# A change to a kernel

A Trainium2 kernel in raw Bass. Each change is traced through the code before it is run; then its result is given, and at the end why.

## The inputs

From the reference program:

~~~python
D_MODEL = 1024
BATCH = 1
SEQ = 1024
DEPTH = 1
SSM_GROUP = 16
SSM_STATE = 64
SSM_WIDTH = D_MODEL // 2
SSM_GROUPS = SSM_WIDTH // SSM_GROUP
HEAD_DIM = 64
ATTN_PATTERNS = ((128, 1), (512, 4), (2048, 16))
N_PATTERNS = len(ATTN_PATTERNS)
HEADS_PER_PATTERN = (D_MODEL // 2) // HEAD_DIM
N_ATTN_HEADS = N_PATTERNS * HEADS_PER_PATTERN
ATTN_WIDTH = N_ATTN_HEADS * HEAD_DIM
ATTN_OUT = HEADS_PER_PATTERN * HEAD_DIM
BLOCK = 128
N_IN = SSM_WIDTH + 3 * ATTN_WIDTH + 2 * D_MODEL
D_FF = 2816
CONV_WIDTH = 3
EPS = 1e-6
kernel_name = "hybrid_s5_dilated_attn_convffn"
_drawn_inputs = setup_inputs
def setup_inputs(seed: int = 0) -> dict:
    key = jax.random.key(seed)
    ks = jax.random.split(key, 24)
    f32 = jnp.float32
    def nrm(k, shape, scale):
        return jax.random.normal(k, shape, f32) * scale
    gp = (DEPTH, SSM_GROUPS, SSM_STATE)
    return {
        'x': nrm(ks[0], (BATCH, SEQ, D_MODEL), 1.0),
        'norm_mix_g': 1.0 + nrm(ks[1], (DEPTH, D_MODEL), 0.02),
        'w_in': nrm(ks[2], (DEPTH, D_MODEL, N_IN), D_MODEL ** -0.5),
        'ssm_lambda_re': -0.5 * jnp.exp(nrm(ks[3], gp, 0.05)),
        'ssm_lambda_im': jnp.broadcast_to(jnp.pi * jnp.arange(SSM_STATE, dtype=f32), gp) + nrm(ks[4], gp, 0.01),
        'ssm_log_dt': jax.random.uniform(ks[5], (DEPTH, SSM_GROUPS), f32, math.log(1e-3), math.log(1e-1)),
        'ssm_b_re': nrm(ks[6], (DEPTH, SSM_GROUPS, SSM_STATE, SSM_GROUP), (2 * SSM_GROUP) ** -0.5),
        'ssm_b_im': nrm(ks[7], (DEPTH, SSM_GROUPS, SSM_STATE, SSM_GROUP), (2 * SSM_GROUP) ** -0.5),
        'ssm_c_re': nrm(ks[8], (DEPTH, SSM_GROUPS, SSM_GROUP, SSM_STATE), SSM_STATE ** -0.5),
        'ssm_c_im': nrm(ks[9], (DEPTH, SSM_GROUPS, SSM_GROUP, SSM_STATE), SSM_STATE ** -0.5),
        'ssm_d': nrm(ks[10], (DEPTH, SSM_WIDTH), 1.0),
        'glu_w_val': nrm(ks[11], (DEPTH, SSM_WIDTH, D_MODEL), SSM_WIDTH ** -0.5),
        'glu_w_gate': nrm(ks[12], (DEPTH, SSM_WIDTH, D_MODEL), SSM_WIDTH ** -0.5),
        'q_norm_g': 1.0 + nrm(ks[13], (DEPTH, HEAD_DIM), 0.02),
        'k_norm_g': 1.0 + nrm(ks[14], (DEPTH, HEAD_DIM), 0.02),
        'w_attn_up': nrm(ks[15], (DEPTH, ATTN_OUT, D_MODEL), ATTN_OUT ** -0.5),
        'w_out': nrm(ks[16], (DEPTH, D_MODEL, D_MODEL), D_MODEL ** -0.5),
        'norm_ffn_g': 1.0 + nrm(ks[17], (DEPTH, D_MODEL), 0.02),
        'ffn_w_gate': nrm(ks[18], (DEPTH, D_MODEL, D_FF), D_MODEL ** -0.5),
        'ffn_w_up': nrm(ks[19], (DEPTH, D_MODEL, D_FF), D_MODEL ** -0.5),
        'ffn_conv_w': nrm(ks[20], (DEPTH, CONV_WIDTH, D_FF), CONV_WIDTH ** -0.5),
        'ffn_conv_b': nrm(ks[21], (DEPTH, D_FF), 0.01),
        'ffn_w_down': nrm(ks[22], (DEPTH, D_FF, D_MODEL), D_FF ** -0.5),
    }
def setup_inputs(seed=0):
    import zlib
    import numpy as np
    out = dict(_drawn_inputs(seed))
    spreads = {}
    factors = {'norm_mix_g': 6.747,
     'ssm_lambda_re': 8.0,
     'ssm_lambda_im': 2.804,
     'ssm_log_dt': 2.904,
     'ssm_b_re': 3.929,
     'ssm_b_im': 3.977,
     'ssm_c_re': 3.93,
     'ssm_c_im': 4.009,
     'q_norm_g': 8.0,
     'k_norm_g': 8.0,
     'norm_ffn_g': 3.701,
     'ffn_conv_b': 8.0}
    for name, (base, spread) in spreads.items():
        noise = np.random.default_rng([zlib.crc32(name.encode()), seed]).standard_normal(out[name].shape)
        drawn = base * np.exp(spread * noise) if base else spread * noise
        out[name] = __import__('jax').numpy.asarray(drawn.astype(out[name].dtype))
    for name, factor in factors.items():
        out[name] = (out[name] * factor).astype(out[name].dtype)
    return out
~~~

## The kernel

This version passes the check below. Parts that the changes do not touch are left out, as marked.

~~~python
from contextlib import ExitStack
import numpy as np
import concourse.bass as bass
from concourse import mybir
F32 = mybir.dt.float32
F32R = mybir.dt.float32r
ALU = mybir.AluOpType
ACT = mybir.ActivationFunctionType
P = 128
T = 1024
D = 1024
KC = D // P
HT = 512
DH = 64
HEADS = 8
HP = HEADS // 2
DIL = (1, 4, 16)
NPAT = len(DIL)
# ... lines 19 to 25 left out
CH = 8
NCH = T // CH
GB = 8
# ... lines 29 to 44 left out
B_ALOOP, B_AEND, B_U3 = 3, 33, 39
B_E1, B_E2, B_F, B_G, B_D, B_END = 40, 56, 72, 80, 84, 106
# ... lines 47 to 50 left out
        self.eng, self.sem, self.base, self.n = eng, sem, 0, 0
    def link(self, ins):
        self.n += 1
        ins.then_inc(self.sem, 1)
        self.eng.wait_ge(self.sem, self.base + self.n)
# ... lines 56 to 61 left out
def bass_hybrid_block(nc, xT, wblocks, wup, masks, consts, gmix, gffn, gqk, lam, bmat, cmat, dsk, cw, smallc, out):
    ctx = ExitStack()
    with ctx:
        def sem(name):
            return ctx.enter_context(nc.semaphore(name))
        def tensors(stack):
            return lambda name, shape, dt=F32: stack.enter_context(nc.sbuf_tensor(name, shape, dt))
        u_scr = nc.dram_tensor("u_scr", [SSM_W, T], F32).ap()
        y_scr = nc.dram_tensor("y_scr", [SSM_W, T], F32).ap()
        o_scr = nc.dram_tensor("o_scr", [HP, P, T], F32).ap()
# ... lines 72 to 77 stand in the diff
        ident, blk_ones, ones = cst_s[:, 0], cst_s[:, 1], cst_s[:, 2]
        small = sb("small", [P, 3])
        sgn, gns, epsc = small[:, 0:1], small[:, 1:2], small[:, 2:3]
# ... lines 81 to 91 left out
        sb = tensors(ctx)
# ... lines 93 to 99 left out
        sb = tensors(ctx)
# ... lines 101 to 112 left out
        sb = tensors(ctx)
# ... lines 114 to 116 left out
        sb = tensors(h_stack)
        hhi = sb("hhi", [P, KC, T], F32R)
        hlo = sb("hlo", [P, KC, T], F32R)
        with ExitStack() as s:
# ... lines 121 to 128 left out
            run_n = sb("run_n", [P, T])
            run_z = sb("run_z", [P, T])
            num = sb("num", [P, T])
            ab_h0 = sb("ab_h0", [P, 2, HT])
            t_num = sb("t_num", [P, 2, HT])
            t_z = sb("t_z", [P, HT])
# ... lines 135 to 137 left out
        with ExitStack() as s:
            sb = tensors(s)
            sb("over_a", [P, 9 * T + T + 2 * T + 4 * T + 4 * HT + HT])
            mask = [sb(f"mask{g}", [P, 2, 256]) for g in range(NPAT)]
# ... lines 142 to 152 stand in the diff
                pr = sb("pr", [P, 12, NGROUP])
                er = sb("er", [P, 9, NGROUP])
# ... lines 155 to 158 left out
            ab = (ab_h0, ab_h1)
# ... lines 160 to 224 left out
        with ExitStack() as s:
# ... lines 226 to 230 left out
            osb = sb("osb", [P, KC // 2, T])
            fhi = sb("fhi", [P, 2, T], F32R)
# ... lines 233 to 239 stand in the diff
        hi_done, lo_done = sem("hi_done"), sem("lo_done")
        groups = sem("groups")
        gm_in, gq_in, gqk_done, xadd_done, gpre = (sem(x) for x in ("gm_in", "gq_in", "gqk_done", "xadd_done", "gpre"))
        const_in, cst_in, small_in, lam_in, x_in = sem("const_in"), sem("cst_in"), sem("small_in"), sem("lam_in"), [sem(f"x_in{i}") for i in range(KC)]
        dve_c, act_c, pool_c, waits = sem("dve_c"), sem("act_c"), sem("pool_c"), sem("waits")
        xsq_done, rs_done, ssx_done = sem("xsq_done"), sem("rs_done"), sem("ssx_done")
        prep_a, prep_b = sem("prep_a"), sem("prep_b")
        rot_done, rt_out = sem("rot_done"), sem("rt_out")
        rq_done, rden_done = sem("rq_done"), sem("rden_done")
        pev, sq_done, ss_done, rn_done, nrm_done = (sem(x) for x in ("pev", "sq_done", "ss_done", "rn_done", "nrm_done"))
# ... lines 250 to 255 stand in the diff
        o_ready, pool_dma, u_out = sem("o_ready"), sem("pool_dma"), sem("u_out")
        o_in, osplit = [sem(f"o_in{i}") for i in range(HP - 1)], sem("osplit")
# ... lines 258 to 267 left out
        t2_done, kt_ev, ln_done = sem("t2_done"), sem("kt_ev"), sem("ln_done")
# ... lines 269 to 297 left out
        def half(ap, h):
            return ap[:, h * HT:(h + 1) * HT]
# ... lines 300 to 303 left out
        def natural(ap, g, h):
            dil = DIL[g]
            v = ap.rearrange("p (i r) -> p r i", r=dil)
            return half(ap, h).rearrange("p (r i) -> p r i", r=1) if dil == 1 else v[:, h * dil // 2:(h + 1) * dil // 2, :]
        def split2(ap, g):
            dil = DIL[g]
            return ap.rearrange("p (r i) -> p r i", r=1 if dil == 1 else dil // 2)
# ... lines 311 to 326 left out
        def _(sp_):
            def load(n, src, par, cols=1024, first=False):
                if not first:
                    sp_.wait_ge(lo_done, n - 1)
                sp_.dma_start(raw[par][:, 0:cols], src).then_inc(loaded[par], 16)
# ... lines 332 to 345 left out
            def load_bc(it):
                sp_.dma_start(b_in[:], bmat.rearrange("p a (b g) c -> b p a g c", g=GB)[it]).then_inc(bc_in, 16)
                sp_.dma_start(c_in[:], cmat.rearrange("p a (b g) c -> b p a g c", g=GB)[it]).then_inc(bc_in, 16)
            def load_uu(it):
                for n in range(CH):
                    sp_.dma_start(uu[GC * n:GC * (n + 1)],
                                  u_scr.rearrange("(b g c) (j k) -> j b c g k", g=GB, c=GC, k=NCH)[CH - 1 - n, it]).then_inc(u_in, 16)
            def load_rt(it):
# ... lines 354 to 369 stand in the diff
            save_u(HP - 1)
            sp_.wait_ge(u_out, 16 * HP + 1)
            load_uu(0)
            load(B_E1 + 2, wup[0], 0, HT)
# ... lines 374 to 380 left out
            sp_.wait_ge(o_ready, 2 * HP)
# ... lines 382 to 506 left out
        def _(pool):
            chain = Chain(pool, pool_c)
            def lo(n, par, cols=1024):
                pool.wait_ge(hi_done, n + 1)
                pool.tensor_tensor(wlo[par][:, 0:cols], raw[par][:, 0:cols], whi[par][:, 0:cols].bitcast(F32),
                                   ALU.subtract).then_inc(lo_done, 1)
# ... lines 513 to 537 left out
            def ssm_ratio():
# ... lines 539 to 546 left out
                link(tt(pr[:, 9], pr[:, 9], li, ALU.mult))
                link(tt(pr[:, 11], pr[:, 11], pr[:, 9], ALU.subtract))
                link(tt(pr[:, 11], pr[:, 11], pr[:, 3], ALU.mult))
# ... lines 550 to 556 stand in the diff
                    last = pool.tensor_scalar(dst[:].rearrange("p g n -> p n g"), src[:], f, None, ALU.mult)
                last.then_inc(prep_b, 1)
            def seeds(hp):
                pool.wait_ge(prep_b, 2)
# ... lines 561 to 570 left out
            def ublock(hp, n):
                rotations(16, NCH)
                pool.sem_inc(rot_done, 1)
            def tb_table(it):
# ... lines 575 to 581 left out
                pool.sem_inc(tb_done, 1)
            def c_table(it, dst, x, y, lo_, n, done):
# ... lines 584 to 589 left out
                pool.sem_inc(done, 1)
# ... lines 591 to 600 left out
            def first():
                pool.memset(rt0[:, :, 0, 0], 1.0)
                pool.memset(rt0[:, :, 1, 0], 0.0)
                pool.sem_inc(rt_out, 1)
# ... lines 605 to 618 left out
                qk_scale(0, 0, 0, 2)
                qk_scale(0, 0, 0, 3)
                ssm_signs()
            def rescale(ag, hp, h):
                nm = natural(num[:, :], ag, h)
                pool.wait_ge(ab_exp, hpc(hp, ag) + h + 1)
                chain.link(pool.tensor_tensor(nm, nm, split2(ab[h][:, 0, :], ag), ALU.mult))
            def weigh(a, ag, hp, h):
                nm = natural(num[:, :], ag, h)
                pool.wait_ge(d_read, 2 * a + h + 2)
                pool.tensor_tensor(nm, nm, split2(t_num[:, h, :], ag), ALU.add).then_inc(merged, 1)
            def normalise(ag, hp, h):
                nm = natural(num[:, :], ag, h)
                pool.wait_ge(merged, hpc(hp, ag) + h + 3)
                pool.wait_ge(rz_done, 2 * hp + h + 1)
                pool.tensor_tensor(nm, nm, natural(run_z[:, :], ag, h), ALU.mult).then_inc(o_ready, 1)
            def slot(n, g, b, a, ag, hp):
                par0 = {0: 0, 1: 1, 2: 0}.get(g)
                for j in range(12):
                    if n is not None and j % 4 == 0:
                        k = j // 4 + 1
# ... lines 640 to 662 stand in the diff
                    if n is None and j == 0:
                        lo(B_E1, 0)
                        pool.wait_ge(prep_b, 2)
                        tb_table(0)
                    if n is None and j == 4:
                        lo(B_E1 + 1, 1)
                        g_table(0)
                        gp_table(0)
            def hpc(hp, ag):
                return 4 * hp + 2 * (ag - 1)
            pool.sem_inc(merged, 2)
# ... lines 674 to 700 left out
            pool.sem_inc(z_done, 2)
            with pool.Fori(0, KC) as m:
# ... lines 703 to 706 left out
                for h in range(2):
# ... lines 708 to 710 left out
                    pool.tensor_tensor(half(zt[:, m, :], h), t2[:, h, :], half(zb2[:], h), ALU.add).then_inc(z_done, 1)
# ... lines 712 to 716 left out
            pool.sem_inc(acc_done, 1)
# ... lines 718 to 727 left out
            def rest(i, u, u_par):
                pool.wait_ge(hi_p, SLOTS * u + i)
                pool.tensor_tensor(piece[i][1], weights(u_par)[i], piece[i][0].bitcast(F32), ALU.subtract).then_inc(lo_p, 1)
# ... lines 731 to 738 left out
            def lo_down(n, par):
                pool.wait_ge(hi_done, n + 1)
                pool.tensor_tensor(dlo[par][:], raw[par][:], dhi[par][:].bitcast(F32), ALU.subtract).then_inc(lo_done, 1)
# ... lines 742 to 745 left out
        def _(pe):
# ... lines 747 to 758 left out
            def sum_squares(n, gi):
                pe.wait_ge(sq_done, 4 * n + gi + 1)
                nc.tensor.matmul(b_nb[:], blk_ones, sq[:, gi % 2, :], start=True, stop=True).then_inc(ss_done, 1)
            def first():
# ... lines 763 to 788 left out
                for i in range(4):
# ... lines 790 to 793 left out
                    if i:
                        pe.wait_ge(ln_done, i)
# ... lines 796 to 810 left out
            def slot(n, g, b, a, ag, hp):
                par0 = {0: 0, 1: 1, 2: 0}.get(g)
                for j in range(12):
# ... lines 814 to 825 left out
                        if part == 1:
                            last.then_inc(groups, 1)
# ... lines 828 to 834 stand in the diff
                                pe.wait_ge(vev_done, 2 * a + 1)
                            for c in range(4):
                                last = nc.tensor.transpose(b_nb[:, c * P:(c + 1) * P], vt[:, (4 * j + c) * P:(4 * j + c + 1) * P], ident)
                            last.then_inc(vt_done, 1)
                    if n is not None and j in (2, 4, 6, 8):
                        gi = (j - 2) // 2
                        if gi == 0:
                            pe.wait_ge(vev_done, 2 * a + 2)
# ... lines 843 to 859 stand in the diff
                        else:
                            pe.wait_ge(tev, 8 * a + 8)
                        for s_ in range(4):
                            last = nc.tensor.transpose(b_t[:, s_ * P:(s_ + 1) * P], stat[h][:, HT + s_ * P:HT + (s_ + 1) * P], ident)
                        last.then_inc(dt_done, 1)
                    if a is not None:
                        if j in (0, 2, 4, 6):
                            if j == 0:
                                pe.wait_ge(nrm_done, 4 * a + 4)
                            else:
                                pe.wait_ge(smx_done, 4 * a + j // 2)
                            for s_ in (j, j + 1):
                                s0 = keys(ag, s_)
                                for x in range(2):
                                    r = slice(DH * x, DH * (x + 1))
                                    last = nc.tensor.matmul(b_s[x][:, 256 * (s_ % 2) + s0:256 * (s_ % 2) + 256],
                                                            qn[ag][r, s_ * P:(s_ + 1) * P],
                                                            kn[ag][r, (s_ - 1) * P + s0:(s_ + 1) * P], start=True, stop=True)
                            last.then_inc(s_done, 1)
                        if j in (4, 6, 8, 10):
# ... lines 880 to 885 stand in the diff
                                    r = slice(DH * x, DH * (x + 1))
                                    for kb in range(k0, 2):
                                        c = (2 * x + kb) * P
                                        last = nc.tensor.matmul(b_o[s_ // 4][r, (s_ % 4) * P:(s_ % 4 + 1) * P], vv[ag][:, s_ - 1 + kb, r],
                                                                ptr[:, s_ % 2, c:c + P], start=kb == k0, stop=kb == 1)
                                last.then_inc(pv_done, 1)
# ... lines 892 to 906 stand in the diff
            def tables(it, first=False):
                pe.wait_ge(tb_done, it + 1)
                if not first:
                    pe.wait_ge(y_ev, 2 * it)
                for sub in range(2):
                    for q4 in range(4):
                        gl = 4 * sub + q4
                        last = nc.tensor.transpose(bank[4 + sub][:, q4 * P:(q4 + 1) * P], tb[:, gl].rearrange("p n c -> p (n c)"), ident)
# ... lines 915 to 933 left out
            def chunk_outputs(it):
# ... lines 935 to 937 left out
                for sub in range(2):
                    for q4 in range(4):
                        gl = 4 * sub + q4
                        ps = bank[4 + sub][:, q4 * P:(q4 + 1) * P]
# ... lines 942 to 951 left out
            def up(m, par, h):
# ... lines 953 to 974 left out
            pe.wait_ge(smx_done, 4 * 12)
            gate(1, 1, 0, 0, bank[3])
            gate(1, 1, 0, 1, bank[3])
            pe.wait_ge(d_read, 2 * 12 + 1)
# ... lines 979 to 1114 left out
            def down(idx, par, start=False, stop=False, free=None):
                ready(B_D + idx)
                for c in range(2):
                    pe.wait_ge(fs_lo, 2 * idx + c + 1)
                    for m in range(4):
                        for h in range(2):
# ... lines 1121 to 1129 left out
                            x, y, ps = half(fhi[:, c, :], h), half(flo[:, c, :], h), dbank(m, h)[:]
# ... lines 1131 to 1145 left out
        def _(act):
# ... lines 1147 to 1154 left out
            act.activation(pr[:, 0], lam_s[:, 2], ACT.Exp).then_inc(prep_a, 1)
            act.wait_ge(prep_b, 1)
# ... lines 1157 to 1159 left out
            for k in range(KC):
                act.wait_ge(x_in[k], 16)
                act.activation(hhi[:, k, :], x0[:, k, :], ACT.Copy, scale=gm[:, k:k + 1]).then_inc(hhi_done, 1)
# ... lines 1163 to 1170 left out
            def rms(rs, banks, n):
                for h in range(2):
                    act.wait_ge(ssx_done, n + h + 1)
                    chain.link(act.activation(half(rs[:], h), banks[h][:], ACT.Ln, scale=1.0 / D, bias=epsc))
                    act.activation(half(rs[:], h), half(rs[:], h), ACT.Exp, scale=-0.5).then_inc(rs_done, 1)
# ... lines 1176 to 1181 left out
            def rnorm(n, gi, free):
# ... lines 1183 to 1185 left out
                act.activation(rn[:, gi % 2, :], b_nb[:], ACT.Ln, scale=1.0 / DH, bias=epsc).then_inc(ln_done, 1)
                act.wait_ge(ln_done, 4 * n + gi + 1)
                if gi >= 2:
                    act.activation(rn[:, gi % 2, :], rn[:, gi % 2, :], ACT.Exp, scale=-0.5).then_inc(rn_done, 1)
                    return
                act.activation(rn[:, gi % 2, :], rn[:, gi % 2, :], ACT.Exp, scale=-0.5).then_inc(rq_done, 1)
                act.wait_ge(rq_done, 2 * n + gi + 1)
                act.activation(rn[:, gi % 2, :], rn[:, gi % 2, :], ACT.Copy, scale=gq[:, 0:1]).then_inc(rn_done, 1)
# ... lines 1194 to 1206 left out
            def reciprocal_z(hp, ag, h):
                nz = natural(run_z[:, :], ag, h)
# ... lines 1209 to 1216 stand in the diff
                        s_ = j - 2
                        act.wait_ge(t_done, 8 * a + s_ + 1)
                        src, dst = (x.rearrange("p (h q) -> p h q", h=2)[:, :, keys(ag, s_):] for x in (b_t[:], ptr[:, s_ % 2, :]))
                        act.activation(dst, src, ACT.Copy).then_inc(tev, 1)
                    if n is not None and j in (2, 4, 6, 8):
                        rnorm(n, (j - 2) // 2, True)
                    if a is not None and j in (0, 2, 4, 6):
                        act.wait_ge(smx_done, 4 * a + j // 2 + 1)
                        for s_ in (j, j + 1):
# ... lines 1226 to 1243 stand in the diff
                act.activation(half(zb[p][:], h), half(zb[p][:], h), ACT.Sigmoid).then_inc(sg_done, 1)
            def e1(it, first=False, last=False):
# ... lines 1246 to 1249 left out
                for sub in range(2):
# ... lines 1251 to 1255 left out
                    act.activation(w1p[:, r, NST:], v[:, :, 0:NST], ACT.Copy, scale=-1.0).then_inc(w1_done, 1)
# ... lines 1257 to 1260 left out
                act.activation(kt[:, 4:8], bank[7][0:GC, :].rearrange("p (g s) -> p g s", s=P), ACT.Copy).then_inc(kt_ev, 1)
# ... lines 1262 to 1272 left out
                for h in range(2):
# ... lines 1274 to 1277 left out
                    for sub in range(2):
                        act.wait_ge(y_done, 2 * it + sub + 1)
                        act.activation(w1p[:, 4 * sub:4 * sub + 4], bank[4 + sub][:].rearrange("p (g s) -> p g s", s=P),
                                       ACT.Copy).then_inc(y_ev, 1)
# ... lines 1282 to 1285 left out
            act.sem_inc(sg_done, 2)
# ... lines 1287 to 1294 left out
            for q in range(HP):
# ... lines 1296 to 1301 left out
                act.activation(yhi[:, q, :], gt[:, q % 2, :], ACT.Copy).then_inc(ysplit_hi, 1)
            def z_hi(k):
                act.wait_ge(z_done, 2 * k + 4)
                act.activation(hhi[:, k, :], zt[:, k, :], ACT.Copy).then_inc(zs_hi, 1)
# ... lines 1306 to 1348 left out
            def copy(dst, i):
                act.activation(dst, pbank(i), ACT.Copy).then_inc(copied, 1)
# ... lines 1351 to 1417 left out
        def _(dve):
            V = nc.vector
            chain = Chain(dve, dve_c)
            link = chain.link
            TT = V.tensor_tensor
            def hi(n, par, cols=1024, need=None):
# ... lines 1424 to 1426 left out
                V.tensor_copy(whi[par][:, 0:cols], raw[par][:, 0:cols]).then_inc(hi_done, 1)
            def ring_use(n, par):
# ... lines 1429 to 1435 stand in the diff
            dve.sem_inc(t2_done, 2)
            dve.sem_inc(x1_done, 4)
            dve.sem_inc(ff_done, 4)
# ... lines 1439 to 1453 left out
            V.tensor_scalar(pr[:, 5], pr[:, 4], 0.5, None, ALU.mult).then_inc(prep_b, 1)
# ... lines 1455 to 1457 left out
            V.reciprocal(pr[:, 3], pr[:, 2]).then_inc(rden_done, 1)
            dve.wait_ge(gq_in, 16)
            V.tensor_scalar(gq[:, 0:1], gq[:, 0:1], gq[:, 1:2], DH ** -0.5, ALU.mult, ALU.mult).then_inc(gqk_done, 1)
            hi(0, 0)
            dve.wait_ge(gm_in, 16)
            for k in range(KC):
                dve.wait_ge(hhi_done, k + 1)
                V.scalar_tensor_tensor(hlo[:, k, :], x0[:, k, :], gm[:, k:k + 1], hhi[:, k, :].bitcast(F32),
                                       ALU.mult, ALU.subtract).then_inc(h_lo, 1)
# ... lines 1467 to 1475 left out
            def evict_u(hp, n, h):
                dve.wait_ge(groups, 2 * n + h + 1)
                if h == 0:
                    dve.wait_ge(u_out, 16 * hp + 1)
                TT(utmp[:].rearrange("p j k -> p k j")[:, h * NCH // 2:(h + 1) * NCH // 2, :],
# ... lines 1481 to 1519 stand in the diff
                nz = natural(run_z[:, :], ag, h)
                link(TT(nz, nz, split2(ab[h][:, 0, :], ag), ALU.mult))
                dve.wait_ge(d_read, 2 * a + h + 2)
                link(TT(nz, nz, split2(t_z[:], ag), ALU.add))
                if ag == NPAT - 1:
                    dve.sem_inc(z_sum, 1)
            def gate_in(it, p, h, bk=None):
                dve.wait_ge(groups, 2 * (B_E1 + (4 * it + 2 * p if not isinstance(it, int) or it else p)) + h + 1)
                if not isinstance(it, int) or it:
                    dve.wait_ge(zb_out[p], 16 * it)
                TT(half(zb[p][:], h), (bk or bank[h])[:], half(rs0[:], h), ALU.mult).then_inc(gpre, 1)
# ... lines 1531 to 1545 left out
            def slot(n, g, b, a, ag, hp):
                par0 = {0: 0, 1: 1, 2: 0}.get(g)
                for j in range(12):
# ... lines 1549 to 1553 left out
                    if a is not None and j < 2:
                        dve.wait_ge(vt_done, 2 * a + j + 1)
                        V.tensor_copy(vv[ag][:, 4 * j:4 * j + 4, :].rearrange("p c d -> p (c d)"), b_nb[:]).then_inc(vev_done, 1)
# ... lines 1557 to 1562 stand in the diff
                        for s_ in (j, j + 1):
                            s0 = keys(ag, s_)
                            for x in range(2):
                                last = V.tensor_tensor_reduce(out=sp[:, s_ % 4, x, s0:], in0=b_s[x][:, 256 * (s_ % 2) + s0:256 * (s_ % 2) + 256],
# ... lines 1567 to 1607 stand in the diff
                        link(V.tensor_copy(ohi[:, q, :], o_st[:, q % 2, :]))
                        TT(olo[:, q, :], o_st[:, q % 2, :], ohi[:, q, :].bitcast(F32), ALU.subtract).then_inc(osplit, 1)
                    hi(B_E1 + 2, 0, HT, need=2 * (B_E1 + 1))
            stage_a(dve, first, slot, ublock)
            dve.wait_ge(o_ready, 2 * HP)
            link(V.tensor_copy(ohi[:, HP - 1, :], num[:]))
            TT(olo[:, HP - 1, :], num[:], ohi[:, HP - 1, :].bitcast(F32), ALU.subtract).then_inc(osplit, 1)
            dve.wait_ge(osplit, HP)
            V.memset(mm_[:], 0.0).then_inc(mm_zero, 1)
            link(V.memset(zz[:, :, 0], 0.0))
            def gated(it, p, block):
                for h in range(2):
# ... lines 1620 to 1622 left out
                    TT(half(zb[p][:], h), bank[2 + h][:], half(zb[p][:], h), ALU.mult).then_inc(zb_done, 1)
# ... lines 1624 to 1632 left out
            def scan(it):
# ... lines 1634 to 1638 left out
                TT(wt[:], zz[:], rt[:, :, 1, 0:NCH], ALU.mult).then_inc(state_done, 1)
            def y_du(q):
                dve.wait_ge(y_in[q], 32)
                V.scalar_tensor_tensor(yraw[:, q, :], uraw[:, q, :], dsk_s[:, q:q + 1], yraw[:, q, :], ALU.mult, ALU.add).then_inc(ydu, 1)
            def y_lo(q):
                dve.wait_ge(ysplit_hi, q + 1)
                TT(ylo[:, q, :], gt[:, q % 2, :], yhi[:, q, :].bitcast(F32), ALU.subtract).then_inc(ysplit, 1)
# ... lines 1646 to 1681 left out
            def z_lo(k):
                dve.wait_ge(zs_hi, k + 1)
                TT(hlo[:, k, :], zt[:, k, :], hhi[:, k, :].bitcast(F32), ALU.subtract).then_inc(zs_lo, 1)
# ... lines 1685 to 1918 left out
    for hp in range(HP - 1):
# ... lines 1920 to 1966 left out
~~~

## The check

Each version is built for the chip and then run in the instruction-level simulator with its race detector on. The run must end, and the outputs must be finite and agree with the reference within bounds. A version can fail by a data race, a semaphore race, a deadlock, NaN or inf, wrong values, a read of memory that it has not written, or a refusal by the build. The simulator fills memory that was never written with NaN and refuses most reads of bytes that still belong to an earlier tile.

## Change 1, to the kernel above

~~~diff
--- before.py
+++ after.py
@@ -72,6 +72,7 @@
         zb_scr = nc.dram_tensor("zb_scr", [KC, P, T], F32).ap()
         x1_scr = nc.dram_tensor("x1_scr", [KC, P, T], F32).ap()
         ff_scr = nc.dram_tensor("ff_scr", [NF, P, T], F32).ap()
+        stat_scr = nc.dram_tensor("stat_scr", [2, 2, T], F32).ap()
         rt_scr = nc.dram_tensor("rt_scr", [NGROUP, NST, 2, NCH + 1], F32).ap()
         sb = tensors(ctx)
         cst_s = sb("cst_s", [P, 3, P])
@@ -142,11 +143,10 @@
             sq = sb("sq", [P, 2, HT])
             rn = sb("rn", [P, 2, HT])
             mx = sb("mx", [P, 2, 2])
-            negm = sb("negm", [P, 8, 2])
-            den = sb("den", [P, 8, 2])
+            sd = sb("sd", [P, 2, 2, 8])
+            st_t = sb("st_t", [P, P])
             utmp = sb("utmp", [P, CH, NCH])
-            rtmp = sb("rtmp", [P, 2, GB, NCH // 2])
-            hx = sb("hx", [P, T])
+            bmd = sb("bmd", [P, 2, T])
             with ExitStack() as s_prep:
                 sb = tensors(s_prep)
                 lam_s = sb("lam_s", [P, 3, NGROUP])
@@ -233,7 +233,9 @@
             flo = sb("flo", [P, 2, T], F32R)
             ff = sb("ff", [P, NF, T])
         dhi, dlo = (dhi0, whi[1]), (dlo0, wlo[1])
-        stat = [hx[:], rtmp[:].rearrange("p a g k -> p (a g k)")]
+        negm, den = sd[:, 0], sd[:, 1]
+        stat = [bmd[:, h, :] for h in range(2)]
+        LAST = 3 * HP - 1
         bank = [ctx.enter_context(nc.psum_tensor(f"bank{i}", [P, HT], F32)) for i in range(8)]
         b_proj, b_nb, b_s, b_t, b_o = bank[0:2], bank[2], bank[3:5], bank[5], bank[6:8]
         loaded = [sem(f"loaded{i}") for i in range(2)]
@@ -250,6 +252,7 @@
         vt_done, vev_done = sem("vt_done"), sem("vev_done")
         s_done, smx_done, exp_done, t_done, tev, pv_done = (sem(x) for x in ("s_done", "smx_done", "exp_done", "t_done", "tev", "pv_done"))
         mask_in = [sem(f"mask_in{g}") for g in range(NPAT)]
+        st_copied, st_out, sm_in, sz_in = (sem(x) for x in ("st_copied", "st_out", "sm_in", "sz_in"))
         mt_done, dt_done, m_read, d_read, ab_exp, merged, stat_done = (
             sem(x) for x in ("mt_done", "dt_done", "m_read", "d_read", "ab_exp", "merged", "stat_done"))
         z_sum, rz_done, ab_in = sem("z_sum"), sem("rz_done"), sem("ab_in")
@@ -354,16 +357,47 @@
                 for u in range(2):
                     sp_.dma_start(rt[NST * u:NST * (u + 1)],
                                   rt_scr.rearrange("(b g) s a k -> b s g a k", g=GB)[it]).then_inc(rt_in, 16)
+            def spread(a, hp, ag):
+                sp_.wait_ge(st_copied, a + 1)
+                sp_.wait_ge(d_read, 2 * a + 1)
+                if ag == 0 and hp:
+                    sp_.wait_ge(o_ready, 2 * hp)
+                if a == 1:
+                    sp_.wait_ge(prep_b, 2)
+                sp_.dma_start(stat_scr.rearrange("i x (s q) -> (i x s) q", q=P), st_t[0:32, :]).then_inc(st_out, 16)
+                sp_.wait_ge(st_out, 16 * (a + 1))
+                for i, done in enumerate((sm_in, sz_in)):
+                    to = (run_n, run_z)[i][:, :] if ag == 0 else bmd[:, i, :]
+                    for x in range(2):
+                        sp_.dma_start(to[DH * x:DH * (x + 1)], stat_scr[i, x].unsqueeze(0).broadcast_to([DH, T])).then_inc(done, 16)
+            def loop_load(hp, b):
+                load(B_ALOOP + 10 * hp + b, wblocks[B_ALOOP + 10 * hp + b], (b + 1) % 2)
             for hp in range(HP - 1):
-                for b in range(10):
-                    load(B_ALOOP + 10 * hp + b, wblocks[B_ALOOP + 10 * hp + b], (b + 1) % 2)
+                for b in range(3):
+                    loop_load(hp, b)
+                if hp:
+                    spread(3 * hp - 1, hp - 1, 2)
+                for b in range(3, 6):
+                    loop_load(hp, b)
+                spread(3 * hp, hp, 0)
+                for b in range(6, 9):
+                    loop_load(hp, b)
+                spread(3 * hp + 1, hp, 1)
+                loop_load(hp, 9)
                 save_u(hp)
                 sp_.wait_ge(rot_done, hp + 1)
                 for u in range(2):
                     sp_.dma_start(rt_scr[NGROUP // 2 * u:NGROUP // 2 * (u + 1)].rearrange("g s a k -> s g a k")
                                   [:, bass.ds(RSTEP * hp, RB)], rt0[NST * u:NST * (u + 1)]).then_inc(rt_out, 16)
-            for n in range(B_AEND, B_E1 + 1):
+            for n in range(B_AEND, B_AEND + 3):
                 load(n, wblocks[n], n % 2)
+            spread(LAST - 3, HP - 2, 2)
+            for n in range(B_AEND + 3, B_AEND + 6):
+                load(n, wblocks[n], n % 2)
+            spread(LAST - 2, HP - 1, 0)
+            for n in range(B_AEND + 6, B_E1 + 1):
+                load(n, wblocks[n], n % 2)
+            spread(LAST - 1, HP - 1, 1)
             sp_.wait_ge(pv_done, 8 * 11)
             load_bc(0)
             load(B_E1 + 1, wblocks[B_E1 + 1], 1)
@@ -550,7 +584,7 @@
             def ssm_coefficients():
                 by_n = [x[:].rearrange("p g n -> p n g") for x in (ccr, cci)]
                 b = [pr[:, 10 + i].unsqueeze(1).broadcast_to([P, CH, NGROUP]) for i in range(2)]
-                flat = rtmp[:].rearrange("p a g k -> p (a g k)")
+                flat = bmd[:, 0, :]
                 cmul(*by_n, er[:, 0:CH], ei[:, 0:CH], *b, flat[:, 0:CH * NGROUP].rearrange("p (n g) -> p n g", n=CH))
             def ssm_signs():
                 for dst, src, f in ((g_b, ei, -1.0), (g_c, ei, sgn), (g_d, er, -1.0)):
@@ -640,23 +674,22 @@
                         lo(b + k, (par0 + k) % 2)
                     if n is not None and j in (3, 5, 7, 9):
                         qk_scale(n, g, b, (j - 3) // 2)
-                    if a and ag == 0 and j == 0:
-                        weigh(a - 1, 2, hp - 1, 1)
-                    if a and ag == 0 and j == 5:
-                        normalise(2, hp - 1, 1)
+                    if a and ag != 1 and j in (4, 6):
+                        pg, ph, h = (ag + 2) % 3, hp - (ag == 0), j // 2 - 2
+                        rescale(pg, ph, h)
+                        weigh(a - 1, pg, ph, h)
+                    if a and ag == 0 and j in (7, 10):
+                        normalise(2, hp - 1, j == 10)
+                    if a and ag == 0 and j == 10:
                         pool.wait_ge(o_ready, 2 * hp)
                         pool.dma_start(o_scr[hp - 1], num[:]).then_inc(pool_dma, 16)
-                    if a is not None and ag > 0 and j in (10, 11):
+                    if g == 2 and j == 11 and hp < HP - 1:
+                        lo(b + 4, 0)
+                    if n is None and j in (10, 11):
                         h = j - 10
-                        if g == 2 and h and hp < HP - 1:
-                            lo(b + 4, 0)
                         rescale(ag, hp, h)
-                        if ag == 1 or n is None or h == 0:
-                            weigh(a, ag, hp, h)
-                        if ag == 2 and n is None:
-                            normalise(ag, hp, h)
-                        elif ag == 2 and h:
-                            normalise(ag, hp, 0)
+                        weigh(a, ag, hp, h)
+                        normalise(ag, hp, h)
                     if ag == 0 and j == 11 and hp < HP - 1:
                         seeds(hp)
                         rotations(1, 16)
@@ -828,7 +861,8 @@
                     if a is not None:
                         if j in (0, 1):
                             if j == 0:
-                                pe.wait_ge(m_read, 2 * a + 1)
+                                if a:
+                                    pe.wait_ge(st_copied, a)
                                 pe.wait_ge(ln_done, 4 * a + 4)
                                 pe.wait_ge(pev, vgroups(ag, hp))
                             else:
@@ -843,17 +877,15 @@
                         else:
                             pe.wait_ge(ln_done, 4 * n + gi)
                         sum_squares(n, gi)
-                    if a is not None and j in (9, 11):
+                    if n is None and j in (9, 11):
                         h = (j - 9) // 2
-                        pe.wait_ge(stat_done, 2 * a + h + 1)
+                        pe.wait_ge(stat_done, h + 1)
                         if h:
-                            pe.wait_ge(m_read, 2 * a + 2)
-                        elif n is not None:
-                            pe.wait_ge(ln_done, 4 * n + 4)
+                            pe.wait_ge(m_read, 1)
                         for s_ in range(4):
                             last = nc.tensor.transpose(b_nb[:, s_ * P:(s_ + 1) * P], stat[h][:, s_ * P:(s_ + 1) * P], ident)
                         last.then_inc(mt_done, 1)
-                    if a is not None and j in (10, 11):
+                    if n is None and j in (10, 11):
                         h = j - 10
                         if h:
                             pe.wait_ge(d_read, 2 * a + 2)
@@ -880,6 +912,8 @@
                             for s_ in (j - 4, j - 3):
                                 if s_ == 0:
                                     pe.wait_ge(vev_done, 2 * a + 2)
+                                if a and s_ % 4 == 0:
+                                    pe.wait_ge(d_read, 2 * a + s_ // 4)
                                 pe.wait_ge(tev, 8 * a + s_ + 1)
                                 k0 = keys(ag, s_) // P
                                 for x in range(2):
@@ -892,15 +926,16 @@
                         if 2 <= j < 10:
                             s_ = j - 2
                             pe.wait_ge(exp_done, 8 * a + s_ + 1)
-                            if s_ == 0:
-                                pe.wait_ge(d_read, 2 * a + 1)
-                            else:
+                            if a or s_:
                                 pe.wait_ge(tev, 8 * a + s_)
                             for x in range(2):
                                 for kb in range(keys(ag, s_) // P, 2):
                                     c = (2 * x + kb) * P
                                     last = nc.tensor.transpose(b_t[:, c:c + P], sp[:, s_ % 4, x, kb * P:(kb + 1) * P], ident)
                             last.then_inc(t_done, 1)
+                        if n is not None and j == 9:
+                            pe.wait_ge(ln_done, 4 * n + 4)
+                            nc.tensor.transpose(b_nb[0:32, 0:P], sd[:].rearrange("p i x s -> p (i x s)"), ident).then_inc(mt_done, 1)
             def vgroups(ag, hp):
                 return 20 * hp + {0: 6, 1: 12, 2: 18}[ag]
             stage_a(pe, first, slot, ublock)
@@ -1209,8 +1244,13 @@
                 act.wait_ge(z_sum, 2 * hp + h + 1)
                 chain.link(act.activation(nz, nz, ACT.Ln))
                 act.activation(nz, nz, ACT.Exp, scale=-1.0).then_inc(rz_done, 1)
+            def weights_exp(ag, hp, h):
+                act.wait_ge(ab_in, 4 * hp + 2 * (ag - 1) + h + 1)
+                act.activation(ab[h][:], ab[h][:], ACT.Exp).then_inc(ab_exp, 1)
             def slot(n, g, b, a, ag, hp):
                 for j in range(12):
+                    if a and ag != 1 and j in (3, 4):
+                        weights_exp((ag + 2) % 3, hp - (ag == 0), j - 3)
                     if n is not None and j % 2 and j < 8:
                         square(n, g, b, j // 2)
                     if a is not None and 2 <= j < 10:
@@ -1226,18 +1266,21 @@
                             s0 = keys(ag, s_)
                             for x in range(2):
                                 last = act.activation(sp[:, s_ % 4, x, s0:], sp[:, s_ % 4, x, s0:], ACT.Exp,
-                                                      bias=negm[:, s_, x:x + 1], accum_out=den[:, s_, x:x + 1])
+                                                      bias=negm[:, x, s_:s_ + 1], accum_out=den[:, x, s_:s_ + 1])
                             last.then_inc(exp_done, 1)
                     if a is not None and j == 8 and hp < HP - 1:
                         act.dma_start(mask[ag][:], masks[ag, hp + 1]).then_inc(mask_in[ag], 16)
-                    if a is not None and ag and j >= 10:
-                        h = j - 10
-                        act.wait_ge(ab_in, 4 * hp + 2 * (ag - 1) + h + 1)
-                        act.activation(ab[h][:], ab[h][:], ACT.Exp).then_inc(ab_exp, 1)
-                        if ag == NPAT - 1 and h:
+                    if a is not None and n is not None and j == 10:
+                        act.wait_ge(mt_done, a + 1)
+                        if a:
+                            act.wait_ge(st_out, 16 * a)
+                        act.activation(st_t[0:32, :], b_nb[0:32, 0:P], ACT.Copy).then_inc(st_copied, 1)
+                    if a and ag == 0 and j in (5, 8):
+                        reciprocal_z(hp - 1, NPAT - 1, j == 8)
+                    if n is None and j >= 10:
+                        weights_exp(ag, hp, j - 10)
+                        if j == 11:
                             reciprocal_z(hp, ag, 0)
-                    if a and ag == 0 and j == 3:
-                        reciprocal_z(hp - 1, NPAT - 1, 1)
             stage_a(act, first, slot, ublock)
             def sigmoid_b(it, p, h):
                 act.wait_ge(gpre, 4 * it + 2 * p + h + 1)
@@ -1429,7 +1472,6 @@
                 if isinstance(n, int):
                     return n // 2 + 1
                 return (n - par) // 2 + 1
-            dve.sem_inc(m_read, 1)
             dve.sem_inc(d_read, 1)
             dve.sem_inc(u_out, 1)
             dve.sem_inc(zb_done, 2)
@@ -1481,39 +1523,40 @@
                    b_proj[h][:].rearrange("p (k j) -> p k j", j=CH), half(rs0[:], h).rearrange("p (k j) -> p k j", j=CH),
                    ALU.mult).then_inc(pev, 1)
             def ublock(hp, n):
-                a = 3 * hp + 1
-                merge_psum(a, 1, hp, 1)
-                evict_u(hp, n, 0)
-                merge_z(a, 1, hp, 1)
-                evict_u(hp, n, 1)
+                for h in range(2):
+                    evict_u(hp, n, h)
             def merge_max(a, ag, hp, h):
-                dve.wait_ge(mt_done, 2 * a + h + 1)
-                nn, ps = natural(run_n[:, :], ag, h), split2(b_nb[:], ag)
                 if ag == 0:
-                    V.tensor_copy(nn, ps).then_inc(m_read, 1)
                     return
+                if a == LAST:
+                    dve.wait_ge(mt_done, LAST + h + 1)
+                else:
+                    dve.wait_ge(sm_in, 32 * (a + 1))
+                nn, new = natural(run_n[:, :], ag, h), split2(b_nb[:] if a == LAST else half(bmd[:, 0, :], h), ag)
                 down, up = (split2(ab[h][:, i, :], ag) for i in range(2))
                 if a == 1 and h == 0:
                     dve.wait_ge(prep_b, 2)
                 dve.wait_ge(merged, 4 * hp + 2 * (ag - 1) + h + 1)
-                dve.wait_ge(m_read, 2 * a + h + 1)
-                link(TT(up, nn, ps, ALU.subtract))
-                TT(nn, nn, ps, ALU.min).then_inc(m_read, 1)
+                link(TT(up, nn, new, ALU.subtract))
+                link(TT(nn, nn, new, ALU.min))
+                if a == LAST:
+                    dve.sem_inc(m_read, 1)
                 link(V.tensor_scalar(down, up, -1.0, 0.0, ALU.mult, ALU.min))
                 V.tensor_scalar(up, up, 0.0, None, ALU.min).then_inc(ab_in, 1)
             def merge_psum(a, ag, hp, h):
-                nm, nz = natural(num[:, :], ag, h), natural(run_z[:, :], ag, h)
                 dve.wait_ge(pv_done, 8 * a + 4 * h + 4)
-                dve.wait_ge(dt_done, 2 * a + h + 1)
+                if a == LAST:
+                    dve.wait_ge(dt_done, h + 1)
+                else:
+                    dve.wait_ge(sz_in, 32 * (a + 1))
                 if ag == 0:
                     if h == 0:
                         dve.wait_ge(pool_dma, 16 * (hp + 1))
-                    V.tensor_copy(nm, split2(b_o[h][:], ag))
-                    V.tensor_copy(nz, split2(b_t[:], ag)).then_inc(d_read, 1)
+                    V.tensor_copy(natural(num[:, :], ag, h), split2(b_o[h][:], ag)).then_inc(d_read, 1)
                     return
                 dve.wait_ge(ab_exp, 4 * hp + 2 * (ag - 1) + h + 1)
                 TT(t_num[:, h, :], b_o[h][:], ab[h][:, 1, :], ALU.mult)
-                TT(t_z[:], b_t[:], ab[h][:, 1, :], ALU.mult).then_inc(d_read, 1)
+                TT(t_z[:], b_t[:] if a == LAST else half(bmd[:, 1, :], h), ab[h][:, 1, :], ALU.mult).then_inc(d_read, 1)
             def merge_z(a, ag, hp, h):
                 if ag == 0:
                     return
@@ -1557,6 +1600,8 @@
                     if a is not None and j in (0, 2, 4, 6):
                         if j == 0:
                             dve.wait_ge(mask_in[ag], 16 * (hp + 1))
+                            if a:
+                                dve.wait_ge(mt_done, a)
                         dve.wait_ge(s_done, 4 * a + j // 2 + 1)
                         dve.sem_inc(waits, 1)
                         dve.wait_ge(h_lo, KC)
@@ -1567,41 +1612,44 @@
                                                               in1=mask[ag][:, x, s0:], scale=1.0, scalar=-3e38, op0=ALU.add, op1=ALU.max,
                                                               accum_out=mx[:, s_ % 2, x:x + 1])
                         link(last)
-                        V.tensor_scalar(negm[:, j:j + 2, :], mx[:], -1.0, None, ALU.mult).then_inc(smx_done, 1)
-                    if a and (ag < 2 or n is None) and j == 0:
-                        merge_psum(a - 1, (ag + 2) % 3, hp - (ag == 0), 1)
-                    if a is not None and j == 11:
+                        V.tensor_scalar(negm[:, :, j:j + 2].rearrange("p x s -> p s x"), mx[:], -1.0, None, ALU.mult).then_inc(smx_done, 1)
+                    if n is None and j == 11:
                         merge_psum(a, ag, hp, 0)
                     if n is not None and j % 2 and (j > 1 or a is None):
                         evict(g, b, j // 2, b_proj[j // 2 % 2])
                     if n is not None and a is not None and j == 1:
                         hi(b + 1, (par0 + 1) % 2, need=2 * b)
-                    if a and (ag < 2 or n is None) and j == 1:
-                        merge_z(a - 1, (ag + 2) % 3, hp - (ag == 0), 1)
+                    if a:
+                        last_step = a - 1, (ag + 2) % 3, hp - (ag == 0)
+                        if j in (1, 2):
+                            merge_max(*last_step, j - 1)
+                        if j in (3, 5):
+                            merge_psum(*last_step, j == 5)
+                        if j in (3, 6):
+                            merge_z(*last_step, j == 6)
                     if n is None and j == 0:
                         hi(B_E1, 0, need=2 * B_U3)
                     if n is None and j in (2, 4):
                         evict_u(hp, B_U3, j // 2 - 1)
                     if n is None and j == 4:
                         hi(B_E1 + 1, 1, need=2 * B_E1)
-                    if a is not None and j in (8, 9):
+                    if n is None and j in (8, 9):
                         h = j - 8
                         dve.wait_ge(exp_done, 8 * a + 4 * h + 4)
                         for i, x in enumerate((negm, den)):
                             last = V.tensor_copy(half(stat[h], i).rearrange("p (s h d) -> p s h d", h=2, d=DH),
-                                                 x[:, 4 * h:4 * h + 4, :].unsqueeze(3).broadcast_to([P, 4, 2, DH]))
+                                                 x[:, :, 4 * h:4 * h + 4].rearrange("p x s -> p s x").unsqueeze(3).broadcast_to([P, 4, 2, DH]))
                         last.then_inc(stat_done, 1)
                     if g == 2 and j == 11 and hp < HP - 1:
                         hi(b + 4, 0, need=2 * (b + 3))
                     if n is None and j >= 10:
                         gate_in(0, 0, j - 10)
-                    if a is not None and j >= 10:
+                    if n is None and j >= 10:
                         merge_max(a, ag, hp, j - 10)
-                    if a is not None and j == 11:
+                    if n is None and j == 11:
                         merge_z(a, ag, hp, 0)
-                        if n is None:
-                            merge_psum(a, ag, hp, 1)
-                            merge_z(a, ag, hp, 1)
+                        merge_psum(a, ag, hp, 1)
+                        merge_z(a, ag, hp, 1)
                 if n is None:
                     for q in range(HP - 1):
                         dve.wait_ge(o_in[q], 16)
~~~

### Trace

1. Hunks in order.
- `stat_scr` [2,2,T] in DRAM is added.
- `negm` and `den` become views of `sd` [P,2,2,8]. `st_t` and `bmd` [P,2,T] appear; `rtmp` and `hx` go.
- `stat` becomes the halves of `bmd`; `LAST` = 11.
- New semaphores: `st_copied`, `st_out`, `sm_in`, `sz_in`.
- SP gains `spread`, placed between loads.
- The scratch of `ssm_coefficients` moves to `bmd[:, 0, :]`.
- Pool merges of step a-1 move to j 4/6, normalising to j 7/10.
- PE: new `b_nb` and `b_o` waits, a 32-column transpose at j 9, and full stat transposes only in the last slot.
- ACT: `weights_exp`, the copy to `st_t`, and moved reciprocals.
- DVE: the initial `m_read` increment goes, `merge_*` reads `bmd`, and the merges move.

2. Space. `rtmp` took 2·8·64·4 = 4096 B and `hx` 4096 B; `bmd` takes 8192 B. `negm` plus `den` and `sd` are both 128 B. `st_t` adds 512 B. Growth is small and the total cannot be formed from the printed lines. Whether unseen lines still name `rtmp` or `hx` is not shown.

3. Is the layout right? The transpose of `sd[:].rearrange("p i x s -> p (i x s)")` takes [128,32] to `b_nb[0:32, 0:P]`: row (i,x,s), column q. ACT copies it to `st_t`, and the DMA writes `"i x (s q) -> (i x s) q"`. Row `stat_scr[i, x]` is thus indexed s·128+q, and goes to partitions 64x..64x+63. The old transpose gave the same layout. `negm[:, :, j:j+2]` permuted to [P,2,2] matches `mx` (s,x). DMA never touches PSUM, since ACT evacuates first.

4. `b_nb` reuse. In slot a, gi=3 of `sum_squares` is read by ACT at j 8. PE at j 9 waits `ln_done, 4 * n + 4` before the small transpose. At the next j 0 PE waits `st_copied, a`: for a=1 that is 1, the copy of step 0. Is `den` complete at j 9? The s_=7 branch just before waits `exp_done, 8 * a + 8`. Both reads and writes are closed.

5. `sd` reuse. DVE at j 0 waits `mt_done, a`. Steps 0..10 give one increment each, so a=5 needs 5, the transpose of step 4. ACT writes `den` only after `smx_done`. In the last slot `merge_max` waits 11+h+1, that is 12 and 13, matching the two full transposes.

6. `b_o` and `b_t`. `d_read` starts at 1 and gains two per step. PE waits `2 * a + s_ // 4`: a=1, s_=0 needs 2 (step 0, h=0), s_=4 needs 3 (h=1). DVE supplies these at j 3 and 5 of the same slot; PE needs them at j 4 and 8. `b_t` is now read by ACT only, and `tev, 8 * a + s_` covers it. At a=0, s_=0 the old wait for 1 was already met by the initial increment.

7. Can SP block a load that is needed before its spread? Iteration hp, index 0..9: slot ag=0 uses 0–2, the next 3–5, the u block is 6, the third slot 7–9. `load` of 5 waits for the lo of 3, which Pool gives at j 8 of the first slot. Then `spread(3hp)` waits for j 10 of that slot. Load 8 waits for the lo of 6 at j 8 of the second slot; load 7, needed at j 11, is already issued. Load 2 of the next iteration waits for its lo 0, at j 8 of the third slot. The tail agrees: after 35, 38 and 40 come spreads 8, 9 and 10. No cycle appears.

8. Chain in slot a (ag 2 or 0): DVE j 1/2 `merge_max` waits `sm_in, 32 * (a + 1)` for step a-1, whose spread step 7 placed before. It gives `ab_in`; ACT j 3/4 gives `ab_exp`; DVE j 3/5 merges; Pool j 4/6 rescales and weighs. `merged` for hp=1, ag=1, h=0 needs 5, and 2+4=6 is present. `normalise` at hp-1=0, h=0 needs merged 5 = 2+2+1, and `rz_done` 1 from ACT j 5 after DVE's `z_sum` at j 3; h=1 uses j 6, 8 and 10. The booleans `j == 10` and `j == 8` work as integers in the slices.

9. Last slot. DVE writes `bmd` at j 8/9 after its reads for step 10 at j 1..5. PE at j 11 waits `m_read, 1`, supplied at DVE j 10 after a linked read. `merge_psum` h=0 needs `dt_done` 1 (PE j 10); PE's second needs `d_read` 24 = 1+22+1. ACT at j 11 exponentiates h=1 before `reciprocal_z`, and DVE supplies `ab_in` before its second `merge_psum`. No loop of waits.

10. Overwrites by the broadcasts. For ag=0, `run_n` and `run_z` are rewritten after `o_ready, 2 * hp`, so the normalising reads are over. `bmd` is rewritten after `d_read, 2 * a + 1`, so both merges of a-1 are complete. For a=1 the scratch use is closed by `prep_b, 2`; a=0 does not write `bmd`. `st_t` is refilled after `st_out, 16 * a`.

11. Is `stat_scr` free when the next spread writes it? For steps with ag 1 or 2, DVE waited both `sm_in` and `sz_in` before `d_read` rose. For ag=0, `merge_max` returns at once, so only `sz_in, 32 * (a + 1)` is waited on. Spread 1 thus writes `stat_scr` with no wait on the two `sm_in` copies of spread 0, which read `stat_scr[0]`. Those copies precede the `sz_in` pair on the same SP queue with the same shape, 64 partitions, hence the same engines. The Trainium skill's page "DMA: Bandwidth & Descriptors" states that when a later descriptor on one engine's queue completes, an earlier one has finished reading, though not writing. The hazard here is against an earlier read, so the full `sz_in` count covers it on the chip. A detector that wants a semaphore for every pair could still object.

12. The unfinished write of that same copy, to `run_n`: its first reader is `merge_max` for ag=1, which waits `sm_in` 64 at a=1. That total needs all four copies, so no mixed increments can meet it. `run_z` is read in `merge_z` after `sz_in`.

13. Weighing: waits, counts, layouts and loads close. The riskiest new access is the rewrite of `stat_scr` after an ag=0 step, closed by `dve.wait_ge(sz_in, 32 * (a + 1))` followed by `d_read`, through queue read order only. If anything fails, a data race there would be met first. The forecast is a pass, with that reservation.

Verdict before the run: it passes the check (chance of passing: 67 in 100).

### Result

The version failed with a data race.

~~~text
RaceCondition: Single-core race (core 0)
READ(num) without proper synchronization with prior op WRITE(num) which is Pool instruction #323, but this READ is only synchronized with Pool instructions through #322.
Prior Instruction I-1491 :  PL TensorTensor wait:S[d_read]>=23 out=[dt.float32@num_set+2:[[1024, 128], [1, 2], [4, 256]]] in=[dt.float32@num_set+2:[[1024, 128], [1, 2], [4, 256]], dt.float32@t_num_set+512:[[1024, 128], [1, 512]]] op=AluOpType.add  update:S[merged]++1
Current Instruction I-1493 :  PL TensorTensor wait:S[ab_exp]>=15 out=[dt.float32@num_set:[[1024, 128], [1, 8], [16, 64]]] in=[dt.float32@num_set:[[1024, 128], [1, 8], [16, 64]], dt.float32@ab_h0_set:[[1024, 128], [1, 512]]] op=AluOpType.mult  update:S[pool_c]++1
~~~

## Trying a fix

The prior instruction waits `d_read` >= 23 = 2·10+1+2: `weigh` of step 10, `ag` 1, `h` 1, which writes half of `num`. The reader waits `ab_exp` >= 15 = 12+2+0+1: `rescale(2, 3, 0)`, whose stride of 16 crosses both halves. Its chain runs back through `ab_in` to `merge_max`, which waits for `merged` 15 = 2+12+1, only the weighing of half 0. Pool's last link, in `rescale` of half 1, is presumably #322. The change moved that weighing from j 11 of the previous slot to j 6 of the last, and no printed Pool work that a wait covers now lies between it and j 10. The repair must wait for `merged` 16. Placed in `rescale` as `hpc(hp, ag) + h + 2`, it covers every earlier weighing at both call sites.

~~~diff
--- before.py
+++ after.py
@@ -656,4 +656,5 @@
             def rescale(ag, hp, h):
                 nm = natural(num[:, :], ag, h)
+                pool.wait_ge(merged, hpc(hp, ag) + h + 2)
                 pool.wait_ge(ab_exp, hpc(hp, ag) + h + 1)
                 chain.link(pool.tensor_tensor(nm, nm, split2(ab[h][:, 0, :], ag), ALU.mult))
~~~

For step 11, half 0, the wait is 12+2+0+2 = 16: the initial 2, twelve weighings of earlier `hp` and two of step 10. Half 1 needs 17, which the weighing just issued supplies. Pool gives every counted increment earlier in its own order, so no wait can close a cycle, and later increments follow the wait. No space or count changes. The remaining risk is a later fault in the last slot or in reuse of freed buffers, still unseen. A pass is likelier than not. Chance of passing: 77 in 100.

The patched version passed the check.

The run confirms that waiting for `merged` clears the race and that no second fault fails the check; the patched version was not run on a chip. The patch cures the fault for the check and keeps every move of the change. It waits more than the fault needs: at half 1, `ag` 2, 17 also counts the half-0 weighing, whose elements are disjoint.

## Why change 1 failed

The deciding rule comes from the message: for the check, Pool's program order alone does not order a read after an earlier Pool write. Waits inside the left-out table bodies likely protected these lines before. The Trainium skill's GPSIMD page requires a completion wait when a different core wrote the partitions. Both operands cover 128 partitions from the same start, so each core rereads its own, and by that page no harm on a chip follows (not run).

On a chip. Only the checker objects to this; by the code and the pages no harm to the result on a chip follows (not run).

The trace in hindsight. Step 8 fell short. It tested "`merged` for hp=1, ag=1, h=0 needs 5, and 2+4=6 is present" and not the ag = 2, h = 0 count, where DVE waits 4·hp+3 although two pattern-1 weighs raise it to 4·hp+4. Step 9 walked the last slot for `bmd` and for loops of waits, and left out Pool's `num`. Step 13's "waits, counts, layouts and loads close" was therefore false for `merged`. Step 6's "`b_t` is now read by ACT only" is also false in the last slot, where DVE reads `b_t[:] if a == LAST` in `merge_psum`; the run did not fail there.

No step compared the `natural` views of different dilations: with dilation 4, half 1 takes residues 2 and 3, and with dilation 16, half 0 takes residues 0 to 7, which include 2, 3, 6 and 7.

The reservation in steps 11 and 13 about `stat_scr` named another place. The patched version has the same lines, and the check accepted them; that settles nothing for a chip, where step 11's queue-read argument stands.

To carry over. When a Pool write and a later Pool read of strided views move so that the waits between them may be gone, compare the views across dilations. Check that the awaited count includes the last overlapping half, since Pool program order alone does not satisfy the checker.
